# A change to a kernel

A Trainium2 kernel in raw Bass. Each change is traced through the code before it is run; then its result is given, and at the end why.

## The inputs

From the reference program:

~~~python
D_MODEL = 2048
BATCH = 1
SEQ = 512
DEPTH = 1
MIX_W = D_MODEL
ATT_W = MIX_W // 2
HEAD_DIM = 128
N_ATT_HEADS = ATT_W // HEAD_DIM
CONV_W = MIX_W // 4
CONV_TAPS = 3
POOL_W = MIX_W - ATT_W - CONV_W
POOL_WINDOWS = (2, 4, 8, 16)
POOL_GROUP = POOL_W // len(POOL_WINDOWS)
Q_BLOCK = 128
LN_EPS = 1e-5
DEEPNORM_ALPHA = (2 * DEPTH) ** 0.25
DEEPNORM_BETA = (8 * DEPTH) ** -0.25
IN_WIDTHS = (ATT_W, ATT_W, ATT_W, ATT_W, N_ATT_HEADS,
             CONV_W, CONV_W, CONV_W, CONV_W, POOL_W, POOL_W)
IN_W = sum(IN_WIDTHS)
IN_SPLITS = tuple(sum(IN_WIDTHS[:i + 1]) for i in range(len(IN_WIDTHS) - 1))
CHUNK = 64
D_MIX = D_MODEL
ATTN_WIDTH = D_MIX // 2
SSD_WIDTH = D_MIX - ATTN_WIDTH
ATTN_HEAD_DIM = 128
ATTN_Q_HEADS = ATTN_WIDTH // ATTN_HEAD_DIM
ATTN_KV_HEADS = 2
ROPE_THETA = 500000.0
ROPE_PARTIAL_DIV = 4
IDX_HEADS = 16
IDX_HEAD_DIM = 64
IDX_TOPK_MAX = 256
SSD_HEAD_DIM = 64
SSD_HEADS = SSD_WIDTH // SSD_HEAD_DIM
SSD_GROUPS = 4
SSD_STATE = 128
SSD_CONV = 4
def setup_inputs(seed=0):
    out = dict(first_inputs(seed))
    for name, value in second_inputs(seed + 1).items():
        if name != "x":
            out[name + "_2"] = value
    return out
def setup_inputs(seed=0):
    import zlib
    import numpy as np
    out = dict(_drawn_inputs(seed))
    spreads = {}
    factors = {'pool_scale': 4.027, 'conv_b_2': 8.0, 'd_skip_2': 2.692, 'ln_b_2': 5.569}
    for name, (base, spread) in spreads.items():
        noise = np.random.default_rng([zlib.crc32(name.encode()), seed]).standard_normal(out[name].shape)
        drawn = base * np.exp(spread * noise) if base else spread * noise
        out[name] = __import__('jax').numpy.asarray(drawn.astype(out[name].dtype))
    for name, factor in factors.items():
        out[name] = (out[name] * factor).astype(out[name].dtype)
    return out
~~~

## The kernel

This version passes the check below. Parts that the changes do not touch are left out, as marked.

~~~python
from contextlib import ExitStack, contextmanager
import concourse.bass as bass
from concourse import mybir
import numpy as np
P = 128
S = 512
D = 2048
QB = S // P
KT = D // P
UNIT = 1024
UK = UNIT // P
HEADS = 8
SSD_HEADS = 16
GROUPS = 4
TOPK = min(256, S // 4)
SCALE = float(P) ** -0.5
W_IDX_SCALE = 16 ** -0.5 * 64 ** -0.5
ALPHA = 2.0 ** 0.25
EPS = 1e-5
BIG = 1e30
INADMISSIBLE = -1e38
TAKEN = -3e38
T_HEAD1 = 1
T_CONV = T_HEAD1 + 4 * HEADS
T_POOL = T_CONV + 4 * 4
T_BACK1 = T_POOL + 2 * 4
T_MISC = T_BACK1 + 16
T_SSD = T_MISC + 1
T_IDX = T_SSD + 6 * GROUPS
T_KV = T_IDX + 8
T_HEAD2 = T_KV + 4
T_BACK2 = T_HEAD2 + 2 * HEADS
T_END = T_BACK2 + 16
ROUNDS = T_END // 2
HALF = D // 2
NORM_CUTS = [(0, 1024, D)] * (QB - 1) + [(0, 1024, 1536, D)]
STORED = [16 * QB, 16 * QB + 16 * (2 * QB + 1)]
LAST_ORDER = [6, 4, 7, 5]
ROW_UNITS = [[4, 5, 6, 7], [2, 3, 4, 6, 7, 5]]
BACK_TILES = 16
X_CUTS = [(0, 2), (2, 4), (4, 8), (8, 12), (12, KT)]
PC = {}
NPAR = 0
# ... lines 44 to 48 left out
    def __init__(self, eng, sem):
        self.eng, self.sem, self.n, self.off = eng, sem, 0, 0
    def __call__(self, ins):
        ins.then_inc(self.sem, 1)
        self.n += 1
        self.eng.wait_ge(self.sem, self.off + self.n)
    @contextmanager
    def loop(self, start, end, per):
        n0 = self.n
        with self.eng.Fori(start, end) as i:
            self.off = (i - start) * per
            yield i
            assert self.n - n0 == per, (self.n - n0, per)
        self.off = 0
        self.n = n0 + per * (end - start)
def at(i, n=1):
    return bass.ds(i, n)
def tile_at(first, n, i=0, per=0):
    return (first + n) // 2 + i * (per // 2), (first + n) % 2
BACK_ORDER = [list(range(12)) + [15, 14, 13, 12], list(range(4)) + list(range(8, 16)) + list(range(4, 8))]
EARLY = 4
def block_kernel(nc, x_t, x_rows, w_fg, stream, params, pool_w, ln1, ln2, rope_idx, rope_qk, out):
    fp32, fp32r = mybir.dt.float32, mybir.dt.float32r
    ACT, ALU, AX = mybir.ActivationFunctionType, mybir.AluOpType, mybir.AxisListType.X
    MULT, ADD, SUB, MIN, MAX = ALU.mult, ALU.add, ALU.subtract, ALU.min, ALU.max
    h_rows = nc.dram_tensor("h_rows", [S, D], fp32, kind="Internal").ap()
    decay_dram = nc.dram_tensor("decay_dram", [2 * SSD_HEADS, S], fp32, kind="Internal").ap()
    cum_dram = nc.dram_tensor("cum_dram", [HEADS, S], fp32, kind="Internal").ap()
    with ExitStack() as ctx:
        def sb(name, shape, dt=fp32):
            return ctx.enter_context(nc.sbuf_tensor(name, shape, dt))
        def sem(name):
            return ctx.enter_context(nc.semaphore(name))
# ... lines 82 to 107 left out
        par = sb("par", [P, NPAR])
        cumT = sb("cumT", [SSD_HEADS, S])
        cumN = sb("cumN", [P, QB, 16])
        dtN = sb("dtN", [P, QB, 16])
# ... lines 112 to 121 left out
        top8 = sb("top8", [P, QB, 8])
        ea = sb("ea", [SSD_HEADS, 1])
        table_of = sb("table_of", [P, 1])
        late_hi = [nc.alloc_sbuf_tensor_at("late_hi0", [P, UNIT], fp32r, offset=kT_at),
# ... lines 126 to 140 left out
        def row(r):
            return feats[:, 4 * r:4 * r + 4, :].rearrange("p a b -> p (a b)")
        def half_row(r, i):
            return row(r)[:, HALF * i:HALF * i + HALF]
        def norm_part(r, i):
            return row(r)[:, NORM_CUTS[r][i]:NORM_CUTS[r][i + 1]]
        rope_i = feats[:, 6:8, :]
        k_idx = vN[:, 1, :, :].rearrange("p j n -> p (j n)")
        XBC = [probs, feats]
        Z = [[probsT[:, 0, :], probsT[:, 1, :]], [feats[:, 4, :], feats[:, 5, :]]]
        LB = [rope_q[:, 0, :], rope_q[:, 1, :], vN[:, 0, :, :].rearrange("p j n -> p (j n)"), gate[:, :]]
        EB = [probsT[:, 3, :], qT[:, :], kT[:, 0, :], kT[:, 1, :]]
        SQ = [tmp[:, :], probsT[:, 2, :]]
        QI = [probs[:, 0, :], probs[:, 1, :], probs[:, 2, :], probs[:, 3, :], probsT[:, 0, :], probsT[:, 1, :],
              feats[:, 0, :], feats[:, 1, :]]
        RELU = [[vT, qT, gate], [bias[:, 0, :], vN[:, 0, :, :].rearrange("p j n -> p (j n)"), probsT[:, 3, :]]]
        banks = [ctx.enter_context(nc.psum_tensor(f"bank{i}", [P, S], fp32)) for i in range(8)]
        ACC, B, O, M = banks[0:2], banks[2:6], banks[6], banks[7]
        SETS = [B, [ACC[1], ACC[0], O, M]]
        BACK_SETS = [SETS, SETS[::-1]]
        TURNED = [B, B, [O, M, B[0], B[1]], [B[2], B[3], O, M]]
        SCORES = [[B[1], B[2], B[3]], [B[0], O, M]]
        NARROW = 4
        def relu_of(t, i, half):
            return RELU[half][0 if t < NARROW else i - 1]
        def scores_of(t, i, half):
            return [B[3], O][half] if t <= NARROW else SCORES[half][i - 1]
# ... lines 168 to 177 left out
        act_steps, dve_steps, pool_steps = sem("act_steps"), sem("dve_steps"), sem("pool_steps")
# ... lines 179 to 194 left out
        ln1_loaded = [sem(f"ln1_loaded{db}") for db in range(4)]
        decay_kept, decay_loaded = sem("decay_kept"), [sem(f"decay_loaded{r}") for r in range(4)]
        prep_turn, prep_turned = sem("prep_turn"), sem("prep_turned")
        prep_ready, decay_spread = sem("prep_ready"), sem("decay_spread")
        idx_roped, idx_scored, idx_summed = sem("idx_roped"), sem("idx_scored"), sem("idx_summed")
# ... lines 200 to 204 left out
        MM_STEPS, VEC_STEPS, EXP_STEPS = 10, 13, 6
        block = ctx.enter_context(nc.Block())
        @block.sync
        def _(sp):
            def load(m, s):
                sp.dma_start(raw[:, s, :], stream[at(4 * m + s - 2), :, :].rearrange("u p n -> p (u n)"))\
                    .then_inc(raw_loaded[s], 16)
            def load_x(c):
                k0, k1 = X_CUTS[c]
                sp.dma_start(feats[:, k0:k1, :], x_t[:, k0:k1, :]).then_inc(x_loaded[c], 16)
# ... lines 215 to 228 left out
            def load_next(m, s):
                sp.wait_ge(lo_ready, 4 * m + s - 7)
                load(m, s)
            def load_decay(g, of, bufs):
                for r in range(4):
                    row = SSD_HEADS * of + 4 * g + r
                    sp.dma_start(bufs[r], decay_dram[row:row + 1, :].to_broadcast([P, S])).then_inc(decay_loaded[r], 16)
            m0, p0 = tile_at(T_SSD, 6)
            with sp.Fori(2, m0 + 2) as m:
                for s in range(4):
                    load_next(m, s)
            for g in range(GROUPS):
                for u in range(12):
                    if u == 2 * p0:
                        if g:
                            sp.wait_ge(ssd_mm, MM_STEPS * (g - 1) + 9)
                        else:
                            sp.wait_ge(decay_kept, 32)
                        load_decay(g, 0, LB)
                    load_next(m0 + 2 + 3 * g + u // 4, u % 4)
# ... lines 249 to 257 left out
            def select(ap, op, fill, base, pattern, mult):
                step(nc.gpsimd.affine_select(out=ap, in_=ap, compare_op=op, fill=fill, base=base,
                                             pattern=pattern, channel_multiplier=mult))
# ... lines 261 to 271 left out
            def low_part(m, s):
                pool.wait_ge(hi_ready, 4 * m + s - 3)
                nc.gpsimd.tensor_sub(w_lo[:, s, :], raw[:, s, :], w_hi[:, s, :].bitcast(fp32)).then_inc(lo_ready, 1)
            def low_parts(start, end):
                with pool.Fori(start, end) as m:
                    for s in range(4):
                        low_part(m, s)
            def rope_k(g):
                k, sines = kT[:, g, :], (vT, gT)[g][:, :]
                pool.wait_ge(rope_q_loaded, 16)
                pool.wait_ge(k_shuffled, g + 1)
                step(nc.gpsimd.tensor_mul(sines, sines, rope_q[:, 1, :]))
                step(nc.gpsimd.tensor_mul(k, k, rope_q[:, 0, :]))
                nc.gpsimd.tensor_add(k, k, sines).then_inc(k_roped, 1)
# ... lines 286 to 300 left out
        def _(pe):
            def mm(o, a, b, start=True, stop=True):
                return nc.tensor.matmul(o, a, b, start=start, stop=stop)
            def turn(o, a):
                k = a.shape[0]
                return nc.tensor.transpose(o, a, ident[0:k, 0:k])
# ... lines 307 to 360 left out
            def head_scores(g):
                for i in range(QB):
                    n = P * (i + 1)
                    mm(B[i][:, 0:n], qT[:, P * i:n], kT[:, g, 0:n]).then_inc(scores_done, 1)
            def head_turn(a):
                for i in range(QB):
                    pe.wait_ge(probs_scaled, 4 * a + i + 1)
                    for j in range(i + 1):
                        last = turn(B[j][:, P * i:P * i + P], probs[:, i, P * j:P * j + P])
                last.then_inc(probs_turned, 1)
            def head_pv(a, g, dst=O):
                pe.wait_ge(probsT_ready, a + 1)
                for j in range(QB):
                    last = mm(dst[:, P * j:S], vN[:, g, j, :], probsT[:, j, P * j:S], j == 0, j == QB - 1)
                last.then_inc(pv_done, 1)
            def turn_v(dst, src):
                for j in range(QB):
                    last = turn(dst[:, P * j:P * j + P], src[:, P * j:P * j + P])
                last.then_inc(v_turned, 1)
            def turn_head_v(h):
                pe.wait_ge(acc_taken, T_HEAD1 + 4 * h + 3)
                turn_v(M, vT)
            def attn_start1(a):
                pe.wait_ge(acc_taken, T_HEAD1 + 4 * a + 2)
                head_scores(0)
            def attn_pv1(a):
                pe.wait_ge(v_ready, a + 1)
                if a:
                    pe.wait_ge(feat_done, a)
                head_pv(a, 0)
            pe.wait_ge(consts, 1)
            def turn_cum():
                pe.wait_ge(cum_ready, 1)
                for i in range(QB):
                    last = turn(O[:, 8 * i:8 * i + 8], cumT[0:HEADS, P * i:P * i + P])
                last.then_inc(cum_turned, 1)
            project_first()
# ... lines 398 to 422 left out
            def pool_window(g):
                pe.wait_ge(pool_in, 4 - g)
                mm(O[:, :], poolw[:, g, :], tmp[:, :]).then_inc(pool_done, 1)
# ... lines 426 to 430 left out
            def back_products(blk, db, n, s, k, r, end):
                e, rows, o = BACK_ORDER[blk][n], slice(P * r, P * r + P), BACK_SETS[blk][db % 2][r][:, :]
                if blk and db == 3 and n >= 12:
                    hi, lo = late_hi[n // 2 - 6][:, S * k:S * k + S], late_lo[n // 2 - 6][:, S * k:S * k + S]
                else:
                    hi, lo = w_hi[:, s, S * k:S * k + S], w_lo[:, s, S * k:S * k + S]
                mm(o, planes_hi[:, e, rows], hi, n == 0, False)
                mm(o, planes_hi[:, e, rows], lo, False, False)
                return mm(o, planes_lo[:, e, rows], hi, False, end)
# ... lines 440 to 490 left out
            SK = BACK_TILES
# ... lines 492 to 497 left out
            project_half(tile_at(T_SSD, 0), 1)
            def prepare():
                pe.wait_ge(prep_turn, 5)
                srcs = [cumT[:, :]] + [bias[0:SSD_HEADS, k, :] for k in range(4)]
                for k, src in enumerate(srcs):
                    for i in range(QB):
                        c = 64 * k + 16 * i
                        last = turn(M[:, c:c + 16], src[:, P * i:P * i + P])
                last.then_inc(prep_turned, 1)
            def spread_decay():
                pe.wait_ge(prep_ready, 1)
                mm(O[:, 0:64], last_row[:, :], ecumN[:, :, :].rearrange("p c h -> p (c h)")).then_inc(decay_spread, 1)
# ... lines 510 to 526 left out
            def idx_between(first=None, second=None):
                after = {}
                for t, places in ((first, (1, 4, 7)), (second, (9, 12, 14))):
                    if t is not None:
                        for i, e in enumerate(places):
                            after[e] = lambda t=t, i=i + 1: idx_scores(t, i)
                return after
            def ssd_tile(n):
                after = {6 * GROUPS + 4: idx_between(0, 1), 6 * GROUPS + 5: idx_between(2, 3)}.get(n, {})
                project(tile_at(T_SSD, n), T_SSD + n - SK - 1, after=after)
            def ssd_turn(g):
                xbc = XBC[g % 2]
                pe.wait_ge(silu_done, 4 * g + 4)
                for c in range(QB):
                    chunk = slice(P * c, P * c + P)
                    last = mm(B[0][:, chunk], xbc[:, 0, chunk], xbc[:, 1, chunk])
                last.then_inc(ssd_mm, 1)
                for src, dst in ((0, B[3]), (2, O), (3, M)):
                    if src == 3 and g:
                        pe.wait_ge(ssd_exp, EXP_STEPS * (g - 1) + 5)
                    for c in range(QB):
                        chunk = slice(P * c, P * c + P)
                        last = turn(dst[:, chunk], xbc[:, src, chunk])
                    last.then_inc(ssd_mm, 1)
            def ssd_states(g):
                pe.wait_ge(ssd_vec, VEC_STEPS * g + 3)
                for c in range(QB - 1):
                    dst = (B[3] if c < 2 else O)[:, 256 * (c % 2):256 * (c % 2) + 256]
                    last = mm(dst, vT[:, P * c:P * c + P], states[:, c, :])
                last.then_inc(ssd_mm, 1)
            def ssd_head(g, r):
                pe.wait_ge(ssd_vec, VEC_STEPS * g + 9 + r)
                lanes = slice(64 * (r % 2), 64 * (r % 2) + 64)
                dst, L, E = B[1 + r // 2], LB[r], EB[r]
                for c in range(QB):
                    chunk = slice(P * c, P * c + P)
                    last = mm(dst[lanes, chunk], xdt[:, c, 64 * r:64 * r + 64], L[:, chunk], True, c == 0)
                    if c:
                        last = mm(dst[lanes, chunk], states[:, c, 64 * r:64 * r + 64], E[:, chunk], False, True)
                last.then_inc(ssd_mm, 1)
            def ssd_squares(g):
                pe.wait_ge(ssd_vec, VEC_STEPS * g + 13)
                mm(M[:, :], ones[:, :], SQ[0], True, False)
                mm(M[:, :], ones[:, :], SQ[1], False, True).then_inc(ssd_mm, 1)
            for it in range(GROUPS + 1):
                g = it - 1
                if it:
                    ssd_tile(6 * it)
                if g >= 1:
                    ssd_squares(g - 1)
                if g >= 0:
                    ssd_turn(g)
                ssd_tile(6 * it + 1)
                if g < 0:
                    prepare()
                else:
                    ssd_states(g)
                ssd_tile(6 * it + 2)
                if g < 0:
                    spread_decay()
                ssd_tile(6 * it + 3)
                if g >= 0:
                    ssd_head(g, 0)
                ssd_tile(6 * it + 4)
                if g >= 0:
                    ssd_head(g, 1)
                ssd_tile(6 * it + 5)
                if g >= 0:
                    ssd_head(g, 2)
                    ssd_head(g, 3)
            project(tile_at(T_IDX, 6), T_IDX + 6 - SK - 1, after=idx_between(None, 4))
            ssd_squares(GROUPS - 1)
            project(tile_at(T_IDX, 7), T_IDX + 7 - SK - 1, after=idx_between(5, 6))
            project(tile_at(T_KV, 0), T_KV - SK - 1, after=idx_between(None, 7))
            for t in range(1, 4):
                project(tile_at(T_KV, t), T_KV + t - SK - 1)
            project(tile_at(T_HEAD2, 0), T_HEAD2 - SK - 1)
            pe.wait_ge(relu_done, 48)
            pe.wait_ge(acc_taken, T_KV + 4 - SK)
            turn_v(O, feats[:, 2, :])
            turn_v(M, feats[:, 3, :])
            project(tile_at(T_HEAD2, 1), T_HEAD2 - SK)
            pe.wait_ge(k_roped, 2)
            pe.wait_ge(v_ready, HEADS + 2)
            def attn_start2(g, h_ready):
                pe.wait_ge(q_roped, h_ready)
                head_scores(g)
            for g, lo_h, hi_h in ((0, 1, 5), (1, 5, 8)):
                with pe.Fori(lo_h, hi_h) as h:
                    a = HEADS + h - 1
                    attn_start2(g, h)
                    project(tile_at(T_HEAD2, 0, h, 2), T_HEAD2 + 2 * h - SK - 1)
                    head_turn(a)
                    project(tile_at(T_HEAD2, 1, h, 2), T_HEAD2 + 2 * h - SK)
                    head_pv(a, g)
            a = 2 * HEADS - 1
            attn_start2(1, 8)
            pe.wait_ge(acc_taken, T_BACK2 - SK)
            pe.wait_ge(feat_done, a + 16)
            project_back(1, T_BACK2, {1: lambda: head_turn(a), 3: lambda: head_pv(a, 1, B[0])}, {})
        @block.scalar
        def _(act):
            step = Steps(act, act_steps)
            def signal(ins, s, value):
                ins.then_inc(s, 1)
                act.wait_ge(s, value)
            def round_first(u, value):
                act.wait_ge(raw_loaded[2 + u], 16)
                signal(nc.scalar.activation(w_hi[:, 2 + u, :], raw[:, 2 + u, :], ACT.Copy), first_hi, value)
            def round_unit(m, s):
                act.wait_ge(unit_used, 4 * m + s - 3)
                act.wait_ge(raw_loaded[s], 16 * m if s < 2 else 16 * (m + 1))
                value = 4 * m - 3 + (LAST_ORDER.index(s + 4) if isinstance(m, int) and m == ROUNDS - 1 else s)
                signal(nc.scalar.activation(w_hi[:, s, :], raw[:, s, :], ACT.Copy), hi_ready, value)
            def round_late(v, n):
                act.wait_ge(raw_loaded[v - 4], 16 * ROUNDS)
                act.wait_ge(rows_taken, 16 + 8)
                signal(nc.scalar.activation(late_hi[v - 6][:, :], raw[:, v - 4, :], ACT.Copy), hi_ready,
                       4 * (ROUNDS - 1) - 3 + n)
            def turn_round(tile):
                m, p = tile
                for u in range(2):
                    round_unit(m + 1, 2 * p + u)
            def take(tile, dst, count, func=ACT.Copy):
                m, p = tile
                act.wait_ge(unit_used, 4 * m + 2 * p + 2)
                signal(nc.scalar.activation(dst, ACC[p][:, :], func), acc_taken, count)
            def take_gate(tile, count):
                take(tile, gate[:, :], count, ACT.Silu)
            def load_table(func):
                step(nc.scalar.activation(table_of[:, :], ones[:, 0:1], func))
            def head_exps(a):
                for i in range(QB):
                    n = P * (i + 1)
                    act.wait_ge(logits_ready, 4 * a + i + 1)
                    signal(nc.scalar.activation(probs[:, i, 0:n], probs[:, i, 0:n], ACT.Exp, bias=nmax[:, i:i + 1],
                                                scale=-1.0, accum_out=rowsum[:, i:i + 1]),
                           probs_ready, 4 * a + i + 1)
            def load_cum_row(a):
                act.dma_start(cum_rows, cum_dram[a:a + 1, :].to_broadcast([P, S])).then_inc(cum_loaded, 16)
            def cut_hi(k, value):
                signal(nc.scalar.activation(planes_hi[:, k, :], feats[:, k, :], ACT.Copy), plane_hi, value)
            def cut_early(blk, first):
                act.wait_ge(unit_used, 2 * first - 1)
                act.wait_ge(feat_done, 24 * blk + EARLY)
                for n in range(EARLY):
                    cut_hi(BACK_ORDER[blk][n], 16 + 32 * blk + n + 1)
# ... lines 674 to 692 left out
            act.wait_ge(fg_turn, 1)
            step(nc.scalar.activation(ls, ls, ACT.Exp))
            signal(nc.scalar.activation(ls, ls, ACT.Ln, bias=1.0), fg_turn, 2)
            for j, dst in enumerate((qT[:, :], kT[:, 0, :], vT[:, :])):
# ... lines 697 to 699 left out
                if j == 1:
                    act.wait_ge(cum_ready, 1)
                    act.dma_start(cum_dram, cumT[0:HEADS, :]).then_inc(cum_stored, 16)
                if j == 2:
                    act.wait_ge(cum_stored, 16)
# ... lines 705 to 710 left out
            take_gate(t, T_HEAD1 + 4)
            load_table(ACT.Exp)
            for h in range(1, HEADS):
                head_exps(h - 1)
# ... lines 715 to 723 left out
                take_gate(t, T_HEAD1 + 4 * h + 4)
                load_table(ACT.Exp)
            head_exps(HEADS - 1)
            load_table(ACT.Silu)
            def conv_tiles(j):
                for k, dst in enumerate((qT[:, :], kT[:, 0, :], vT[:, :], gate[:, :])):
                    t = tile_at(T_CONV, k, j, 4)
                    turn_round(t)
                    if k == 0:
                        act.wait_ge(feat_done, HEADS + j)
                    take(t, dst, T_CONV + 4 * j + k + 1, ACT.Silu if k == 3 else ACT.Copy)
# ... lines 735 to 766 left out
                def load_resid(db):
                    act.dma_start(resid[db % 2][:, :, :],
                                  rows_in[:, S * db:S * db + S].rearrange("(m p) d -> p m d", p=P))\
                        .then_inc(resid_loaded[db % 2], 16)
# ... lines 771 to 795 left out
                def root(r):
                    n = 4 * blk + r + 1
                    act.wait_ge(var_ready, n)
                    signal(nc.scalar.activation(rstd[:, r, 0:1], mv[:, r, 1:2], ACT.Sqrt, bias=EPS), root_ready, n)
                def scale_rows(r, part):
                    n = 4 * blk + r + 1
                    act.wait_ge(rstd_ready, n)
                    signal(nc.scalar.activation(part, part, ACT.Identity, bias=rstd[:, r, 1:2], scale=rstd[:, r, 0:1]),
                           rows_scaled, n)
                def store_rows(r):
                    for i in range(len(NORM_CUTS[r]) - 1):
                        act.wait_ge(rest_normed, 2 * r + i + 1)
                        act.dma_start(out[P * r:P * r + P, NORM_CUTS[r][i]:NORM_CUTS[r][i + 1]], norm_part(r, i))\
                            .then_inc(rows_stored, 16)
# ... lines 810 to 817 left out
                                                           bias=par[:, PC["ln1_b"] + e:PC["ln1_b"] + e + 1],
                                                           scale=par[:, PC["ln1_g"] + e:PC["ln1_g"] + e + 1])
                            signal(ins, act_scaled, 2 * r + b + 1)
                        else:
                            act.wait_ge(bank_scaled, 2 * r + b - 1)
                        signal(nc.scalar.activation(
                            planes_hi[:, 4 * b:4 * b + 4, P * r:P * r + P],
                            bank[:, :].rearrange("p (k n) -> p k n", k=4), ACT.Copy), plane_hi, 32 + n)
                def store_z(r):
                    act.wait_ge(rest_scaled, r + 1)
                    act.dma_start(h_rows[P * r:P * r + P, :], row(r)).then_inc(rows_stored, 16)
                if blk == 0:
                    root(0)
                    scale_rows(0, half_row(0, 0))
                    root(1)
                    scale_rows(1, half_row(1, 0))
                    cut_turned(0)
                    root(2)
                    scale_rows(2, half_row(2, 0))
                    turn_round(tile_at(first, 14))
                    cut_turned(1)
                    turn_round(tile_at(first, 15))
                    root(3)
                    scale_rows(3, half_row(3, 0))
                    cut_turned(2)
                    cut_turned(3)
                    for r in range(QB):
                        store_z(r)
                else:
                    for r in range(QB):
                        root(r)
                        if r:
                            store_rows(r - 1)
                    store_rows(QB - 1)
            back_and_norm(0, T_BACK1, x_rows, {EARLY: lambda: turn_round(tile_at(T_POOL, 7))})
            SK = BACK_TILES
            act.wait_ge(planes_ready, 48)
            turn_round(tile_at(T_MISC, 0))
            take(tile_at(T_MISC, 0), gT[:, :], T_MISC - SK + 1)
            R = [bias[0:SSD_HEADS, k, :] for k in range(4)]
            act.wait_ge(prep_turn, 1)
            step(nc.scalar.activation(ea[:, :], par[0:SSD_HEADS, PC["a_log"]:PC["a_log"] + 1], ACT.Exp))
            step(nc.scalar.activation(R[1], R[1], ACT.Exp))
            signal(nc.scalar.activation(R[1], R[1], ACT.Ln, bias=1.0), prep_turn, 2)
            act.wait_ge(prep_turn, 3)
            step(nc.scalar.activation(R[1], R[1], ACT.Exp))
            signal(nc.scalar.activation(R[2], cumT[:, :], ACT.Exp), prep_turn, 4)
            act.dma_start(decay_dram[0:SSD_HEADS, :], cumT[:, :]).then_inc(decay_kept, 16)
            act.dma_start(decay_dram[SSD_HEADS:2 * SSD_HEADS, :], R[2]).then_inc(decay_kept, 16)
            def ssd_silu(it, k):
                act.wait_ge(acc_taken, T_SSD - SK + 6 * it + k + 1)
                xbc = XBC[it % 2][:, k, :]
                signal(nc.scalar.activation(xbc, xbc, ACT.Silu), silu_done, 4 * it + k + 1)
            def ssd_tile(it, k):
                n = 6 * it + k
                m, p = tile_at(T_SSD, n)
                if it == GROUPS and k >= 4:
                    idx_tile((m, p), 2 * k - 8, 2 * k - 7)
                else:
                    round_unit(m + 1, 2 * p)
                    if it < GROUPS and 1 <= k <= 4:
                        ssd_silu(it, k - 1)
                    round_unit(m + 1, 2 * p + 1)
                if k == 0 and it >= 2:
                    ssd_root(it - 2)
                if it == GROUPS:
                    if k == 0:
                        act.wait_ge(feat_done, 16 + 2 * (it - 1))
                    take((m, p), QI[k], T_SSD - SK + n + 1)
                elif k >= 4:
                    if it >= 2:
                        act.wait_ge(feat_done, 16 + 2 * (it - 1))
                    if it == 1:
                        act.wait_ge(rows_stored, STORED[0])
                    act.wait_ge(acc_taken, T_SSD - SK + n)
                    take((m, p), Z[it % 2][k - 4], T_SSD - SK + n + 1, ACT.Silu)
            def ssd_exps(g, r):
                act.wait_ge(ssd_vec, VEC_STEPS * g + 5 + r)
                signal(nc.scalar.activation(LB[r], LB[r], ACT.Exp), ssd_exp, EXP_STEPS * g + r + 1)
            def ssd_root(g):
                act.wait_ge(ssd_mm, MM_STEPS * g + 10)
                n = EXP_STEPS * g + 5
                signal(nc.scalar.activation(gT[:, :], M[:, :], ACT.Ln, bias=EPS, scale=1.0 / 256), ssd_exp, n)
                signal(nc.scalar.activation(gT[:, :], gT[:, :], ACT.Exp, scale=-0.5), ssd_exp, n + 1)
            def relu_scores(t):
                for i in range(1, QB):
                    for half in range(2):
                        n = 6 * t + 2 * i - 1 + half
                        act.wait_ge(idx_scored, n)
                        if t == NARROW:
                            act.wait_ge(idx_summed, 6 * t)
                        elif n > 2:
                            act.wait_ge(idx_summed, n - 6 if t > NARROW else n - 2)
                        w = P * (i + 1)
                        signal(nc.scalar.activation(relu_of(t, i, half)[:, 0:w], scores_of(t, i, half)[:, 0:w], ACT.Relu),
                               relu_done, n)
            def idx_tile(tile, first=None, second=None):
                m, p = tile
                if first is not None:
                    relu_scores(first)
                round_unit(m + 1, 2 * p)
                if second is not None:
                    relu_scores(second)
                round_unit(m + 1, 2 * p + 1)
            for it in range(GROUPS + 1):
                for k in range(6):
                    ssd_tile(it, k)
                    if it == 1 and k == 0:
                        act.wait_ge(rows_stored, STORED[0])
# ... lines 927 to 956 left out
            take_gate(t, T_HEAD2 - SK + 2)
            load_table(ACT.Exp)
            def head_tiles2(h):
                head_exps(HEADS + h - 1)
# ... lines 961 to 973 left out
                take_gate(t, T_HEAD2 - SK + 2 * h + 2)
                load_table(ACT.Exp)
            with step.loop(1, HEADS - 1, 2) as h:
                head_tiles2(h)
# ... lines 978 to 980 left out
        def _(dve):
            V = nc.vector
            step = Steps(dve, dve_steps)
            def signal(ins, s, value):
                ins.then_inc(s, 1)
                dve.wait_ge(s, value)
            def stt(o, a, scalar, b, op0, op1):
                return V.scalar_tensor_tensor(out=o, in0=a, scalar=scalar, in1=b, op0=op0, op1=op1)
            def waited():
                dve.sem_inc(waits_passed, 1)
            def col(name, i=0):
                return par[:, at(PC[name] + i)]
            def cut_lo(k, value):
                dve.wait_ge(plane_hi, value)
                signal(V.tensor_sub(planes_lo[:, k, :], feats[:, k, :], planes_hi[:, k, :].bitcast(fp32)),
                       planes_ready, value)
            def cut_back(blk, start, end):
                for n in range(start, end):
                    cut_lo(BACK_ORDER[blk][n], 16 + 32 * blk + n + 1)
            def logit_bias(a):
                dve.wait_ge(cum_loaded, 16 * (a + 1))
                for i in range(QB):
                    n = P * (i + 1)
                    step(stt(bias[:, i, 0:n], cum_rows[:, 0:n], cumN[:, i, at(a)], causal[:, S - n:S], SUB, ADD))
            def head_softmax(a):
                for i in range(QB):
                    n = P * (i + 1)
                    dve.wait_ge(scores_done, 4 * a + i + 1)
                    step(stt(probs[:, i, 0:n], B[i][:, 0:n], -SCALE, bias[:, i, 0:n], MULT, ADD))
                    signal(V.tensor_reduce(nmax[:, i:i + 1], probs[:, i, 0:n], AX, MIN), logits_ready, 4 * a + i + 1)
            def head_scale(a):
                for i in range(QB):
                    n = P * (i + 1)
                    dve.wait_ge(probs_ready, 4 * a + i + 1)
                    step(V.reciprocal(rinv[:, i:i + 1], rowsum[:, i:i + 1]))
                    signal(V.tensor_scalar(probs[:, i, 0:n], probs[:, i, 0:n], rinv[:, i:i + 1], None, MULT),
                           probs_scaled, 4 * a + i + 1)
            def head_take_turned(a):
                dve.wait_ge(probs_turned, a + 1)
                for j in range(QB):
                    ins = V.tensor_copy(probsT[:, j, P * j:S], B[j][:, P * j:S])
                    if j < QB - 1:
                        step(ins)
                    else:
                        signal(ins, probsT_ready, a + 1)
            def head_finish(a, tile, count, gate_taken, src=O):
                dve.wait_ge(pv_done, a + 1)
                dve.wait_ge(acc_taken, gate_taken)
                signal(V.tensor_mul(feats[:, at(tile), :].rearrange("p a n -> p (a n)"), src[:, :], gate[:, :]),
                       feat_done, count)
            def take_v(g, count):
                dve.wait_ge(v_turned, count)
                signal(V.tensor_copy(vN[:, g, :, :].rearrange("p j n -> p (j n)"), M[:, :]), v_ready, count)
            def first_low(u, value):
                dve.wait_ge(first_hi, value)
                signal(V.tensor_sub(w_lo[:, 2 + u, :], raw[:, 2 + u, :], w_hi[:, 2 + u, :].bitcast(fp32)),
                       first_ready, value)
# ... lines 1038 to 1057 left out
            step(stt(xs, xs, 0.0, ls, MIN, SUB))
            signal(V.tensor_tensor_scan(cumT[0:HEADS, :], probs[0:HEADS, 0, :], xs, 0.0, MULT, ADD), cum_ready, 1)
            dve.wait_ge(cum_turned, 1)
            step(V.tensor_copy(cumN[:, :, 0:HEADS], O[:, 0:32].rearrange("p (i h) -> p i h", i=QB)))
# ... lines 1062 to 1076 left out
            def conv_mixer(j):
                dve.wait_ge(acc_taken, T_CONV + 4 * j + 4)
                step(V.tensor_mul(padded[:, 16:16 + S], kT[:, 0, :], vT[:, :]))
                step(V.tensor_scalar(tmp[:, :], padded[:, 14:14 + S], col("conv_w", 3 * j), None, MULT))
                for c in (1, 2):
                    step(stt(tmp[:, :], padded[:, 14 + c:14 + c + S], col("conv_w", 3 * j + c), tmp[:, :], MULT, ADD))
                step(V.tensor_mul(tmp[:, :], tmp[:, :], qT[:, :]))
                signal(V.tensor_mul(feats[:, at(HEADS + j), :].rearrange("p a n -> p (a n)"), tmp[:, :], gate[:, :]),
                       feat_done, HEADS + j + 1)
# ... lines 1086 to 1110 left out
                def take_rows(db, r):
                    signal(stt(feats[:, 4 * r + db, :], resid[db % 2][:, r, :], ALPHA, BACK_SETS[blk][db % 2][r][:, :],
                               MULT, ADD), rows_taken, 16 * blk + 4 * db + r + 1)
                    step(V.bn_stats(stats[:, r, db, :], feats[:, 4 * r + db, :]))
                def scales(r):
                    n = 4 * blk + r + 1
                    dve.wait_ge(root_ready, n)
                    step(V.reciprocal(rstd[:, r, 0:1], rstd[:, r, 0:1]))
                    signal(V.tensor_scalar(rstd[:, r, 1:2], mv[:, r, 0:1], rstd[:, r, 0:1], -1.0, MULT, MULT),
                           rstd_ready, n)
                def norm_rows(r):
                    for i in range(len(NORM_CUTS[r]) - 1):
                        c0, c1 = NORM_CUTS[r][i], NORM_CUTS[r][i + 1]
                        part = norm_part(r, i)
                        step(stt(part, part, mv[:, r, 0:1], gamma[:, c0:c1], SUB, MULT))
                        signal(stt(part, part, rstd[:, r, 0:1], beta[:, c0:c1], MULT, ADD),
                               rest_normed, 2 * r + i + 1)
                def row_done(r):
                    if r < QB - 1:
                        dve.wait_ge(rows_summed, (QB - 1) * blk + r + 1)
                    else:
                        dve.wait_ge(unit_used, 2 * (first + 16))
                    take_rows(3, r)
                    signal(V.bn_aggr(mv[:, r, :], stats[:, r, :, :]), var_ready, 4 * blk + r + 1)
                def scale_rest(r):
                    part = half_row(r, 1)
                    signal(V.tensor_scalar(part, part, rstd[:, r, 0:1], rstd[:, r, 1:2], MULT, ADD), rest_scaled, r + 1)
                def scale_turned(r):
                    for b in (2, 3):
                        dve.wait_ge(rows_turned, 4 * r + b + 1)
                        for k in range(4):
                            cols, e = TURNED[r][b][:, P * k:P * k + P], 4 * b + k
                            ins = V.tensor_scalar(cols, cols, col("ln1_g", e), col("ln1_b", e), MULT, ADD)
                        signal(ins, bank_scaled, 2 * r + b - 1)
                def cut_turned(r):
                    for b in range(4):
                        n = 32 + 4 * r + b + 1
                        dve.wait_ge(plane_hi, n)
                        signal(V.tensor_sub(planes_lo[:, 4 * b:4 * b + 4, P * r:P * r + P],
                                            TURNED[r][b][:, :].rearrange("p (k n) -> p k n", k=4),
                                            planes_hi[:, 4 * b:4 * b + 4, P * r:P * r + P].bitcast(fp32)),
                               planes_ready, n)
                def finish_resid(db):
                    dve.wait_ge(resid_loaded[db % 2], 16 * (2 * blk + db // 2 + 1))
                    if blk:
                        x = resid[db % 2][:, :, :]
                        dve.wait_ge(ln1_loaded[db], 32)
                        step(V.tensor_mul(x, x, gamma1[db][:, :].unsqueeze(1).to_broadcast([P, QB, S])))
                        step(V.tensor_add(x, x, beta1[db][:, :].unsqueeze(1).to_broadcast([P, QB, S])))
# ... lines 1160 to 1184 left out
                    scale_turned(3)
                    cut_turned(3)
                else:
                    dve.wait_ge(ln_loaded, 32)
                    for r in range(QB):
                        row_done(r)
                        scales(r)
                        norm_rows(r)
            back_and_norm(0, T_BACK1)
            SK = BACK_TILES
            def rope(dst, src, lanes, table, mask, ins_signal, value, scratch):
                waited()
                step(V.stream_shuffle(scratch[0:lanes, :], src[0:lanes, :], mask))
                step(V.tensor_mul(scratch[0:lanes, :], scratch[0:lanes, :], table[0:lanes, 1, :]))
                step(V.tensor_mul(dst[0:lanes, :], src[0:lanes, :], table[0:lanes, 0, :]))
                ins = V.tensor_add(dst[0:lanes, :], dst[0:lanes, :], scratch[0:lanes, :])
                if ins_signal is None:
                    step(ins)
                else:
                    signal(ins, ins_signal, value)
            swap8 = [i + 8 if i < 8 else i - 8 if i < 16 else i for i in range(32)]
            swap16 = [(i + 16) % 32 for i in range(32)]
            R = [bias[0:SSD_HEADS, k, :] for k in range(4)]
            dve.wait_ge(acc_taken, T_MISC - SK + 1)
            step(V.tensor_copy(R[0], gT[64:80, :]))
            step(V.tensor_scalar(R[0], R[0], par[0:SSD_HEADS, PC["dt_bias"]:PC["dt_bias"] + 1], None, ADD))
            signal(stt(R[1], R[0], -1.0, R[0], MULT, MIN), prep_turn, 1)
            step(V.tensor_copy(R[3], gT[96:112, :]))
            step(V.tensor_scalar(R[3], R[3], W_IDX_SCALE, None, MULT))
            step(V.tensor_copy(k_idx[0:64, :], gT[0:64, :]))
            step(V.memset(R[2], 1.0))
            dve.wait_ge(prep_turn, 2)
            step(stt(R[0], R[0], 0.0, R[1], MAX, ADD))
            step(V.tensor_scalar(R[1], R[0], ea[:, 0:1], -1.0, MULT, MULT))
            for c in range(QB):
                chunk = slice(P * c, P * c + P)
                step(V.tensor_tensor_scan(cumT[:, chunk], R[2][:, chunk], R[1][:, chunk], 0.0, MULT, ADD))
            for c in range(QB):
                chunk, end = slice(P * c, P * c + P), P * c + P - 1
                ins = V.tensor_scalar(R[1][:, chunk], cumT[:, chunk], -1.0, cumT[:, end:end + 1], MULT, ADD)
                if c < QB - 1:
                    step(ins)
                else:
                    signal(ins, prep_turn, 3)
            dve.wait_ge(prep_turn, 4)
            signal(V.tensor_mul(R[1], R[1], R[0]), prep_turn, 5)
            def take_prepared():
                dve.wait_ge(prep_turned, 1)
                for k, dst in enumerate((cumN, dtN, wN, ecumN, widxN)):
                    ins = V.tensor_copy(dst[:, :, :], M[:, 64 * k:64 * k + 64].rearrange("p (c h) -> p c h", c=QB))
                    if k < 4:
                        step(ins)
                    else:
                        signal(ins, prep_ready, 1)
            def take_decay():
                dve.wait_ge(decay_spread, 1)
                step(V.tensor_copy(chunk_decay[:, :, :], O[:, 0:64].rearrange("p (c h) -> p c h", c=QB)))
            def conv_tile(n):
                it, k = divmod(n, 6)
                if it == GROUPS:
                    dve.wait_ge(acc_taken, T_SSD - SK + n + 1)
                    rope(QI[k], QI[k], P, rope_i, swap8, idx_roped, k + 1, padded[:, 16:16 + S])
                    return
                dve.wait_ge(unit_used, 2 * (T_SSD + n) + 2)
                dve.wait_ge(acc_taken, T_SSD - SK + n)
                src, dst, ch = ACC[(T_SSD + n) % 2], XBC[it % 2][:, k, :], 4 * it + k
                step(V.tensor_scalar(dst, src[:, :], col("conv_w2", 4 * ch + 3), col("conv_b2", ch), MULT, ADD))
                for back in (1, 2, 3):
                    ins = stt(dst[:, back:S], src[:, 0:S - back], col("conv_w2", 4 * ch + 3 - back), dst[:, back:S], MULT, ADD)
                    if back < 3:
                        step(ins)
                    else:
                        signal(ins, acc_taken, T_SSD - SK + n + 1)
            def ssd_rows(g):
                mm0, vv0 = MM_STEPS * g, VEC_STEPS * g
                dve.wait_ge(ssd_mm, mm0 + 2)
                signal(V.tensor_copy(vT[:, :], B[3][:, :]), ssd_vec, vv0 + 1)
                for t, src in ((0, O), (1, M)):
                    dve.wait_ge(ssd_mm, mm0 + 3 + t)
                    for col_of, dst in ((dtN, xdt), (wN, states)):
                        for h in range(2):
                            d = dst[:, :, P * t + 64 * h:P * t + 64 * h + 64]
                            x = src[:, :].rearrange("p (c f) -> p c f", c=QB)[:, :, 64 * h:64 * h + 64]
                            ins = V.tensor_mul(d, x, col_of[:, :, at(4 * g + 2 * t + h)].to_broadcast([P, QB, 64]))
                            if col_of is wN and h:
                                signal(ins, ssd_vec, vv0 + 2 + t)
                            else:
                                step(ins)
            def segments(g, r, value):
                dve.wait_ge(decay_loaded[r], 32 * (g + 1))
                for c in range(QB):
                    cols = LB[r][:, P * c:P * c + P]
                    ins = V.tensor_scalar(cols, cols, cumN[:, c, at(4 * g + r)], 0.0, SUB, MIN)
                    if c < QB - 1:
                        step(ins)
                    else:
                        signal(ins, ssd_vec, VEC_STEPS * g + value)
            def operands(g, r, value):
                dve.wait_ge(ssd_exp, EXP_STEPS * g + r + 1)
                L, E = LB[r], EB[r]
                step(V.tensor_mul(L, L, B[0][:, :]))
                signal(V.tensor_mul(E, E, XBC[g % 2][:, 1, :]), ssd_vec, VEC_STEPS * g + value)
            def ssd_carry(g):
                dve.wait_ge(ssd_mm, MM_STEPS * g + 5)
                step(V.tensor_copy(states[:, 1, :], B[3][:, 0:256]))
                for c in (1, 2):
                    new, old = states[:, c + 1, :], states[:, c, :]
                    dec = chunk_decay[:, c, at(4 * g, 4)].unsqueeze(2).to_broadcast([P, 4, 64])
                    step(V.tensor_mul(new.rearrange("p (h f) -> p h f", h=4), old.rearrange("p (h f) -> p h f", h=4), dec))
                    ins = V.tensor_add(new, new, (B[3][:, 256:512] if c == 1 else O[:, 0:256]))
                    if c == 1:
                        step(ins)
                    else:
                        signal(ins, ssd_vec, VEC_STEPS * g + 4)
            def ssd_gated(g):
                dve.wait_ge(ssd_mm, MM_STEPS * g + 9)
                dve.wait_ge(acc_taken, T_SSD - SK + 6 * g + 6)
                for t in range(2):
                    sq, z = SQ[t], Z[g % 2][t]
                    step(stt(sq, XBC[g % 2][:, 2 + t, :], col("d_skip", 2 * g + t), B[1 + t][:, :], MULT, ADD))
                    step(V.tensor_mul(z, z, sq))
                    ins = V.tensor_mul(sq, z, z)
                    if t:
                        signal(ins, ssd_vec, VEC_STEPS * g + 13)
                    else:
                        step(ins)
            def ssd_normed(g):
                dve.wait_ge(ssd_exp, EXP_STEPS * g + 6)
                for t in range(2):
                    signal(stt(feats[:, HEADS + 2 * g + t, :], Z[g % 2][t], col("norm_w", 2 * g + t), gT[:, :],
                               MULT, MULT), feat_done, 17 + 2 * g + t)
            def sum_scores(t):
                for i in range(1, QB):
                    for half in range(2):
                        n = 6 * t + 2 * i - 1 + half
                        w = P * (i + 1)
                        dve.wait_ge(relu_done, n)
                        relu, wi = relu_of(t, i, half)[:, 0:w], widxN[:, i, 2 * t + half:2 * t + half + 1]
                        if t == 0 and half == 0:
                            ins = V.tensor_scalar(bias[:, i, 0:w], relu, wi, None, MULT)
                        else:
                            ins = stt(bias[:, i, 0:w], relu, wi, bias[:, i, 0:w], MULT, ADD)
                        signal(ins, idx_summed, n)
            def rope_q_idx(t):
                dve.wait_ge(acc_taken, T_IDX - SK + t + 1)
                rope(QI[t], QI[t], P, rope_i, swap8, idx_roped, t + 1, padded[:, 16:16 + S])
            conv_tile(0)
            take_prepared()
            conv_tile(1)
            conv_tile(2)
            take_decay()
            conv_tile(3)
            for it in range(1, GROUPS + 1):
                g = it - 1
                if it >= 2:
                    ssd_gated(it - 2)
                else:
                    dve.wait_ge(rows_stored, STORED[0])
                if it < GROUPS:
                    conv_tile(6 * it)
                if it >= 2:
                    ssd_normed(it - 2)
                ssd_rows(g)
                scores = B[0][:, :].rearrange("p (c n) -> p c n", c=QB)
                step(V.tensor_mul(scores, scores, upper[:, :].unsqueeze(1).to_broadcast([P, QB, P])))
                if it == GROUPS:
                    conv_tile(6 * it)
                conv_tile(6 * it + 1)
                ssd_carry(g)
                for r in range(4):
                    segments(g, r, 5 + r)
                if it == 1:
                    dve.wait_ge(rope_i_loaded, 16)
                    rope(k_idx, k_idx, 64, rope_i, swap8, None, 0, bias[:, 0, :])
                    step(V.tensor_copy(k_idx[64:128, :], k_idx[0:64, :]))
                conv_tile(6 * it + 2)
                operands(g, 0, 9)
                operands(g, 1, 10)
                if it < GROUPS:
                    conv_tile(6 * it + 3)
                operands(g, 2, 11)
                operands(g, 3, 12)
                if it == GROUPS:
                    conv_tile(6 * it + 3)
            sum_scores(0)
            sum_scores(1)
            rope_q_idx(4)
            sum_scores(2)
            sum_scores(3)
            ssd_gated(GROUPS - 1)
            rope_q_idx(5)
            sum_scores(4)
            rope_q_idx(6)
            sum_scores(5)
            ssd_normed(GROUPS - 1)
            sum_scores(6)
# ... lines 1381 to 1384 left out
            def shuffle_k(g):
                dve.wait_ge(acc_taken, T_KV - SK + 1 + g)
                signal(V.stream_shuffle((vT, gT)[g][:, :], kT[:, g, :], swap16), k_shuffled, g + 1)
            def rope_head(h):
                dve.wait_ge(acc_taken, T_HEAD2 - SK + 2 * h + 1)
                rope(qT, tmp, P, rope_q, swap16, q_roped, h + 1, padded[:, 16:16 + S])
# ... lines 1391 to 1412 left out
            def head2(h):
                a = HEADS + h - 1
                head_softmax(a)
                head_scale(a)
                head_take_turned(a)
                rope_head(h)
# ... lines 1419 to 1450 left out
def tile_units(w, cols):
    t = np.zeros((D, P), np.float32)
    used = np.asarray(cols) >= 0
    t[:, :len(cols)][:, used] = w[:, np.asarray(cols)[used]]
    return t.reshape(2, UK, P, P).transpose(0, 2, 1, 3).reshape(2, P, UNIT)
def back_units(w, order):
    w = w.reshape(KT, P, 4, S)[np.asarray(order)]
    return w.reshape(KT // 2, 2, P, 4, S).transpose(3, 0, 2, 1, 4).reshape(32, P, UNIT)
def kernel(**inputs):
# ... lines 1460 to 1486 left out
    def put(name, x):
        par[:x.shape[0], PC[name]:PC[name] + x.shape[1]] = x
# ... lines 1489 to 1514 left out
    args = [nc.dram_tensor(f"in_{n}", v.shape, _mybir.dt.from_np(v.dtype), kind="ExternalInput").ap()
            for n, v in arrays.items()]
    out = nc.dram_tensor("out", (S, D), _mybir.dt.float32, kind="ExternalOutput").ap()
# ... lines 1518 to 1521 left out
~~~

## The check

Each version is built for the chip and then run in the instruction-level simulator with its race detector on. The run must end, and the outputs must be finite and agree with the reference within bounds. A version can fail by a data race, a semaphore race, a deadlock, NaN or inf, wrong values, a read of memory that it has not written, or a refusal by the build. The simulator fills memory that was never written with NaN and refuses most reads of bytes that still belong to an earlier tile.

## Change 1, to the kernel above

~~~diff
--- before.py
+++ after.py
@@ -577,15 +577,15 @@
                 if g >= 0:
                     ssd_turn(g)
                 ssd_tile(6 * it + 1)
-                if g < 0:
-                    prepare()
-                else:
+                if g >= 0:
                     ssd_states(g)
                 ssd_tile(6 * it + 2)
                 if g < 0:
+                    prepare()
+                ssd_tile(6 * it + 3)
+                if g < 0:
                     spread_decay()
-                ssd_tile(6 * it + 3)
-                if g >= 0:
+                else:
                     ssd_head(g, 0)
                 ssd_tile(6 * it + 4)
                 if g >= 0:
@@ -859,11 +859,12 @@
             step(nc.scalar.activation(ea[:, :], par[0:SSD_HEADS, PC["a_log"]:PC["a_log"] + 1], ACT.Exp))
             step(nc.scalar.activation(R[1], R[1], ACT.Exp))
             signal(nc.scalar.activation(R[1], R[1], ACT.Ln, bias=1.0), prep_turn, 2)
-            act.wait_ge(prep_turn, 3)
-            step(nc.scalar.activation(R[1], R[1], ACT.Exp))
-            signal(nc.scalar.activation(R[2], cumT[:, :], ACT.Exp), prep_turn, 4)
-            act.dma_start(decay_dram[0:SSD_HEADS, :], cumT[:, :]).then_inc(decay_kept, 16)
-            act.dma_start(decay_dram[SSD_HEADS:2 * SSD_HEADS, :], R[2]).then_inc(decay_kept, 16)
+            def prepare_exps():
+                act.wait_ge(prep_turn, 3)
+                step(nc.scalar.activation(R[1], R[1], ACT.Exp))
+                signal(nc.scalar.activation(R[2], cumT[:, :], ACT.Exp), prep_turn, 4)
+                act.dma_start(decay_dram[0:SSD_HEADS, :], cumT[:, :]).then_inc(decay_kept, 16)
+                act.dma_start(decay_dram[SSD_HEADS:2 * SSD_HEADS, :], R[2]).then_inc(decay_kept, 16)
             def ssd_silu(it, k):
                 act.wait_ge(acc_taken, T_SSD - SK + 6 * it + k + 1)
                 xbc = XBC[it % 2][:, k, :]
@@ -878,6 +879,8 @@
                     if it < GROUPS and 1 <= k <= 4:
                         ssd_silu(it, k - 1)
                     round_unit(m + 1, 2 * p + 1)
+                if n == 0:
+                    prepare_exps()
                 if k == 0 and it >= 2:
                     ssd_root(it - 2)
                 if it == GROUPS:
@@ -1226,8 +1229,9 @@
                     step(ins)
                 else:
                     signal(ins, prep_turn, 3)
-            dve.wait_ge(prep_turn, 4)
-            signal(V.tensor_mul(R[1], R[1], R[0]), prep_turn, 5)
+            def prepare_scaled():
+                dve.wait_ge(prep_turn, 4)
+                signal(V.tensor_mul(R[1], R[1], R[0]), prep_turn, 5)
             def take_prepared():
                 dve.wait_ge(prep_turned, 1)
                 for k, dst in enumerate((cumN, dtN, wN, ecumN, widxN)):
@@ -1329,8 +1333,9 @@
                 dve.wait_ge(acc_taken, T_IDX - SK + t + 1)
                 rope(QI[t], QI[t], P, rope_i, swap8, idx_roped, t + 1, padded[:, 16:16 + S])
             conv_tile(0)
+            prepare_scaled()
+            conv_tile(1)
             take_prepared()
-            conv_tile(1)
             conv_tile(2)
             take_decay()
             conv_tile(3)
~~~

### Trace

1. Hunks in the diff's order.
 - PE loop: at `it = 0`, `prepare()` moves from between tiles 1 and 2 to between tiles 2 and 3, and `spread_decay()` from between tiles 2 and 3 to between tiles 3 and 4. Banks M and O; semaphores prep_turn, prep_turned, prep_ready, decay_spread. `ssd_states` and `ssd_head(g, 0)` move only in form.
 - ACT: the wait for `prep_turn` 3, two Exps and two DMAs become `prepare_exps`. It touches R[1], R[2] (bias), cumT, decay_dram and decay_kept.
 - ACT `ssd_tile`: at `n == 0` it calls `prepare_exps()` after the two `round_unit` calls.
 - DVE: the wait for 4 and the R[1] *= R[0] product become `prepare_scaled`.
 - DVE calls: conv_tile(0), prepare_scaled, conv_tile(1), take_prepared, conv_tile(2), take_decay, conv_tile(3).

2. PE branches for g >= 0. Per trip: tile 6it+1, `ssd_states(g)`, tile 6it+2, tile 6it+3, `else: ssd_head(g, 0)`, tile 6it+4. Before, `ssd_states` stood after tile +1 and `ssd_head(g, 0)` after tile +3. Trips it = 1, 2, 3 and 4 are therefore identical, and the ssd_mm count stays at 10 per group. Only it = 0 differs.

3. Numbers: T_MISC = 73, T_SSD = 74, SK = 16. Before the SSD tiles acc_taken is 58 (`T_MISC - SK + 1`). Taking tile n raises it to 59+n. PE tile n waits for `T_SSD + n - SK - 1` = 57+n. Tile 0 is (37, 0), tile 2 is (38, 0), tile 6 is (40, 0).

4. Does the new order close a cycle at tiles 0 and 1? DVE signals prep_turn 3, then conv_tile(0) waits for `unit_used` 2*74+2 = 150 and acc_taken 58. PE finishes tile 0 through `project_half(tile_at(T_SSD, 0), 1)`, before any prep wait in the printed code. The bodies of project, project_half and the lines around them are left out, but the change does not alter them. ACT has already done `turn_round(tile_at(T_MISC, 0))`, which rounds tile 1's units. ACT `ssd_tile(0, 0)` runs round_unit(38, 0) with `unit_used` >= 4*38-3 = 149, and round_unit(38, 1) with >= 150. Both need tile 0 only, so prepare_exps is reached without any help from conv_tile(0).

5. The prep chain. prepare_exps waits for prep_turn 3, which DVE has signalled before conv_tile(0). ACT makes it 4. DVE, after conv_tile(0) (acc_taken 59), waits for 4 and makes it 5. PE tile 1 waits for 58 and tile 2 for 59, with tile 2's units rounded in step 4. PE then meets `pe.wait_ge(prep_turn, 5)`; neither ACT's nor DVE's path to 5 needs anything PE issues after tile 2. That place is free of a cycle.

6. Next places. DVE conv_tile(1) needs tile 1 complete and acc_taken 59, and gives 60. take_prepared waits for prep_turned 1, which PE gives after tile 2. Tile 3 on PE waits for 60, given before take_prepared, and for units rounded in ACT `ssd_tile(0, 1)`. There ACT rounds one unit, runs `ssd_silu(0, 0)` on acc_taken 59, and rounds the other; the unit waits need tile 1 only. PE then waits for `prep_ready` 1, which take_prepared gives. DVE conv_tile(2) needs tile 2 and gives 61. take_decay waits for decay_spread, coming after tile 3, whose needs are all met. Tile 4 waits for 61, given before take_decay. conv_tile(3) gives 62, on which ACT's silu(0, 3), tile 5 and tile 4's take depend. ACT silu(0, 2) waits for 61 and silu(0, 1) for 60. Each wait has an earlier supplier.

7. SP: could the later decay DMAs block the weight stream? `m0, p0` is (40, 0), so SP loads rounds 2 to 41 before `sp.wait_ge(decay_kept, 32)`. Load (41, 3) needs lo_ready 160, which is round 40 slot 3, rounded by ACT during tile n = 5. The DMAs were issued at tile 0, long before, and wait on nothing that SP issues after its `decay_kept` wait. The Trainium skill's DMA page says only the full count means that all data landed. The wait is for 32, both DMAs complete, so a partial count cannot satisfy it.

8. Semaphore prep_turn takes steps 1 (DVE), 2 (ACT), 3 (DVE), 4 (ACT), 5 (DVE). Each incrementer has waited for the previous value, and `signal` waits for its own. Nothing else increments it in the printed code, so each threshold has a single possible source. The acc_taken increments stay 59, 60, 61, 62 on DVE, then ACT with `act.wait_ge(acc_taken, T_SSD - SK + n)`, 62 for tile 4.

9. Operands across the gap. Between prep_turn 3 and 5, DVE now runs conv_tile(0), which reads ACC[0] and par and writes probs[:, 0, :]. R lives in bias and cumT is a separate tensor, so R[0], R[1], R[2] and cumT are untouched. ACT's roundings write w_hi only. conv_tile(1), now before take_prepared, writes probs[:, 1, :] while PE may be transposing cumT and bias into M, which shares nothing with it. silu(0, 0) reads probs[:, 0, :] after its acc_taken wait.

10. Bank M. The Trainium skill states that two engines on one bank and quadrant collide even at different columns. prepare writes M (bank 7) only after prep_turn 5, after DVE's cut_turned work in program order with waits. take_prepared reads M after prep_turned. The next writer of M is `ssd_turn(0)`, after spread_decay's wait for prep_ready, signalled on the last M copy; the earlier four copies are `step`ped.

11. Bank O. spread_decay writes it with ecumN, complete by prep_ready (ecumN is k = 3, stepped before k = 4). Is take_decay's read done before ssd_turn(0) writes O? `pe.wait_ge(silu_done, 4)` needs silu(0, 3), which needs acc_taken 62 from conv_tile(3), after take_decay's stepped copy. The read is ordered. Other tiles write ACC, banks 0 and 1, so conv reads of ACC do not meet M or O.

12. Later overwrites. bias[:, 0, :] is rope scratch at it = 1, after DVE saw prep_turned. bias[:, 2, :] is first rewritten in sum_scores(0), after `segments` waited for decay_loaded, behind SP's decay_kept 32, so the DMA read of R[2] is finished. cumN and dtN first serve at it = 1, `ssd_rows(0)` and `segments`, after take_prepared. chunk_decay serves in ssd_carry, after take_decay.

13. Names. `n` is set as `6 * it + k` at the top of ACT's ssd_tile, and 0 occurs once, so 4 is signalled once. R, ea and step exist at the calls. All three prep functions are called once. Values: exp of R[1], then times dt R[0], unchanged. Operand shapes and engines are unchanged too.

14. Weighing: no cycle, no ambiguous semaphore and no unordered overlap was found, and the counts agree. The riskiest new access is PE's delayed write of O in spread_decay against DVE's take_decay and the later ssd_turn(0) write. It is closed by `dve.wait_ge(decay_spread, 1)` and by silu_done 4 through conv_tile(3). The forecast is that the version passes; the residual risk lies in the left-out project bodies.

Verdict before the run: it passes the check (chance of passing: 94 in 100).

### Result

The version passed the check.

## Why change 1 passed

A near version failed with a data race:

~~~text
PsumBankConflict: PSUM bank conflict (core 0): PE WRITE(bank6) and the earlier DVE READ(bank6) both use PSUM bank 6, partitions 0-31, and nothing orders them: the earlier instruction is DVE instruction #438 and engine PE is only synchronized with DVE instructions through #437.
Prior Instruction I-10687 : DVE TensorCopy wait:S[decay_spread]>=1 out=[dt.float32@chunk_decay_set:[[64, 128], [1, 64]]] in=[dt.float32@bank6_set:[[512, 128], [1, 64]]]  update:S[dve_steps]++1
[cut]
~~~

From that version to this one:

~~~diff
--- before.py
+++ after.py
@@ -1338,6 +1338,6 @@
             take_prepared()
             conv_tile(2)
+            take_decay()
             conv_tile(3)
-            take_decay()
             for it in range(1, GROUPS + 1):
                 g = it - 1
~~~

The weakest place is bank 6, `O`. At `it = 0` PE writes it in `spread_decay()`, and DVE copies it out in `take_decay()`. The next PE write to `O` is in `ssd_turn(0)`, which has no wait of its own on that copy. What orders it is the count that `conv_tile(3)` raises afterwards: the copy runs inside `step`, and then `conv_tile(3)` signals acc_taken 62. PE needs 62 for tile 5, and `pe.wait_ge(silu_done, 4 * g + 4)` needs it again through `ssd_silu(0, 3)`.

The near version calls `take_decay()` after `conv_tile(3)`. Acc_taken 62 then says nothing of the copy. The message fits: the copy into chunk_decay is DVE #438, and PE is synchronized only through #437, likely the last tap of `conv_tile(3)`. The PE write is not named; it is likely the turn into `O` in `ssd_turn(0)`.

The deciding rule comes from the message and the PSUM page of the Trainium skill: accesses by two engines to one bank and quadrant must be ordered.

The moved prep chain does not deadlock. `prepare_exps` and `conv_tile(0)` need only tile 0, and PE asks for prep_turn 5 only after tile 2.

The trace in hindsight. Step 11 decided it: it named the copy from `O`, the next write in `ssd_turn(0)`, and the path through acc_taken 62 and silu_done 4. That is the very order the near version loses. Recounted: T_SSD 74, SK 16, tile waits 57+n, counts 59+n, unit_used 150, lo_ready 160 for load (41, 3). Steps 4 and 5 rested on left-out `project` and `project_half`, and the claim in step 10 about earlier users of bank M partly on the left-out lines of `back_and_norm`. The pass settles for the simulator that the moved prep chain neither hangs nor races; a run on a chip is not run.

To carry over. When a read of a shared PSUM bank is moved along its engine's order, find the next write to that bank by another engine and check that the count it waits for is still raised after the read. A later call on the reading engine may be the only thing that carries that order.
